# A change to a kernel

A Trainium2 kernel in raw Bass. Each change is traced through the code before it is run; then its result is given, and at the end why.

## The inputs

From the reference program:

~~~python
D_MODEL = 1024
BATCH = 1
SEQ = 256
DEPTH = 1
GRID_W = 64
CTX_LEN = 256
A_HEADS = 8
A_HEAD_DIM = 64
D_A = A_HEADS * A_HEAD_DIM
LORA_W = 64
LORA_A = 64
LORA_G = 128
B_HEADS = 8
B_HEAD_DIM = 64
D_B = B_HEADS * B_HEAD_DIM
WIN_H = 8
WIN_W = 16
N_EXPERTS = 16
N_GROUPS = 4
EXPERTS_PER_GROUP = N_EXPERTS // N_GROUPS
TOP_K = 2
D_EXPERT = 512
RMS_EPS = 1e-6
GN_EPS = 64e-5
IN_SPLITS = (D_A, D_A, D_A, 2 * LORA_W, 2 * LORA_A, LORA_G, D_B, D_B, D_B, D_MODEL, D_MODEL)
IN_COLS = sum(IN_SPLITS)
IN_OFFSETS = tuple(int(o) for o in np.cumsum(IN_SPLITS)[:-1])
DEPTH_2 = 2
HEAD_DIM = 64
Q_BLOCK = 128
MIX_W = 256
N_BRANCH = 4
SB_HEADS = 4
NSA_HEADS = 4
NSA_GATES = 3
CMP_LEN = 32
CMP_STRIDE = 16
SEL_LEN = 64
SEL_TOPK = 16
WINDOW = 512
RET_HEADS = 4
RET_CHUNK = 128
GLA_HEADS = 4
GLA_DK = 32
GLA_DV = 64
GLA_LOWRANK = 16
GLA_TAU = 16.0
GLA_CHUNK = 64
PEER_HEADS = 8
N_KEYS = 128
N_EXPERTS_2 = N_KEYS * N_KEYS
PEER_TOPK = 16
PEER_QDIM = 256
PEER_BLOCK = 128
LN_EPS = 1e-5
def setup_inputs(seed=0):
    out = dict(first_inputs(seed))
    for name, value in second_inputs(seed + 1).items():
        if name != "x":
            out[name + "_2"] = value
    return out
def setup_inputs(seed=0):
    import zlib
    import numpy as np
    out = dict(_drawn_inputs(seed))
    spreads = {}
    factors = {'rw_w_lora_b': 4.612,
     'rw_k_a': 3.291,
     'rw_ln_g': 3.457,
     'rw_ln_b': 5.805,
     'na_q_g': 6.798,
     'na_k_g': 8.0,
     'na_rpb': 3.301,
     'nsa_cmp_pos_2': 5.32,
     'ret_gn_g_2': 26.851,
     'ret_gn_b_2': 25.591,
     'gla_w_alpha_2': 4.84,
     'gla_b_alpha_2': 8.0,
     'gla_norm_g_2': 24.931,
     'nsa_cmp_wk_2': 3.187}
    for name, (base, spread) in spreads.items():
        noise = np.random.default_rng([zlib.crc32(name.encode()), seed]).standard_normal(out[name].shape)
        drawn = base * np.exp(spread * noise) if base else spread * noise
        out[name] = jnp.asarray(drawn.astype(out[name].dtype))
    for name, factor in factors.items():
        out[name] = (out[name] * factor).astype(out[name].dtype)
    return out
~~~

## The kernel

This version passes the check below. Parts that the changes do not touch are left out, as marked.

~~~python
from contextlib import ExitStack
import numpy as np
import concourse.bass as bass
from concourse import mybir
F32 = mybir.dt.float32
F32R = mybir.dt.float32r
U32 = mybir.dt.uint32
I32 = mybir.dt.int32
ALU = mybir.AluOpType
ACT = mybir.ActivationFunctionType
AX = mybir.AxisListType.X
P = 128
D = 1024
KT = D // P
SEQ = 256
CTX = 256
ALL = CTX + SEQ
TT = SEQ // P
TILE = 2048
RING = 6
COLUMNS = (slice(0, TILE // 2), slice(TILE // 2, TILE))
NH = 8
HD = 64
PAIRS = NH // 2
CH = 64
# ... lines 26 to 29 left out
D_EXP = 512
DECAY = float(np.exp(-0.5))
NEG = -1e30
class Stage:
    def __init__(self, nc, name):
        self.nc, self.name, self.sems, self.count = nc, name, {}, {}
    def __getitem__(self, what):
        if what not in self.sems:
            self.sems[what] = self.nc.alloc_semaphore(f"{self.name}_{what}")
            self.count[what] = 0
        return self.sems[what]
    def wait(self, eng, what, n):
        if n > 0:
            eng.wait_ge(self[what], n)
    def link(self, eng, ins, what):
        ins.then_inc(self[what], 1)
        self.count[what] += 1
        eng.wait_ge(self[what], self.count[what])
    def close(self):
        self.nc.clear_and_free_semaphores(list(self.sems.values()))
        self.nc.all_engine_barrier()
class Core:
    def __init__(self, nc, ctx):
        self.nc, self.ctx = nc, ctx
        self.bank = [ctx.enter_context(nc.psum_tensor(f"bank{i}", [P, 512], F32)) for i in range(8)]
        self.ring = ctx.enter_context(nc.sbuf_tensor("ring", [P, RING, TILE], F32))
    def keep(self, name, shape, dt=F32):
        return self.ctx.enter_context(self.nc.sbuf_tensor(name, shape, dt))
def constants_square():
    i, j = np.arange(P)[:, None], np.arange(P)[None, :]
    same = (i // CH) == (j // CH)
# ... lines 61 to 79 left out
SQUARE = list(constants_square())
EPS = [RMS_EPS, GN_EPS, LN_EPS, 1.0]
# ... lines 82 to 86 left out
def load_all(nc, name, pairs):
    S = Stage(nc, name)
    with nc.Block() as block:
        @block.sync
        def _(sp):
            for dst, src in pairs:
                sp.dma_start(dst, src).then_inc(S["loaded"], 16)
            sp.wait_ge(S["loaded"], 16 * len(pairs))
    S.close()
def product(pe, out, terms):
    for n, (lhsT, rhs) in enumerate(terms):
        ins = pe.matmul(out, lhsT, rhs, start=(n == 0), stop=(n == len(terms) - 1))
    return ins
def keep_busy(pe, C, out, n):
    for _ in range(n):
        pe.matmul(out, C.sq["ones"], C.wide, start=True, stop=True)
def split_product(pe, out, a, b, first, last):
    pe.matmul(out, a[0], b[0], start=first, stop=False)
    pe.matmul(out, a[0], b[1], start=False, stop=False)
    return pe.matmul(out, a[1], b[0], start=False, stop=last)
def split_high(S, act, pairs):
    for src, high, low in pairs:
        act.activation(high, src, ACT.Copy).then_inc(S["acts_high"], 1)
def split_low(S, dve, pairs):
    for n, (src, high, low) in enumerate(pairs):
        dve.wait_ge(S["acts_high"], n + 1)
        dve.tensor_tensor(low, src, high.bitcast(F32), ALU.subtract).then_inc(S["acts_low"], 1)
def split(C, name, pairs):
    S = Stage(C.nc, name)
    with C.nc.Block() as block:
        @block.scalar
        def _(act):
            split_high(S, act, pairs)
        @block.vector
        def _(dve):
            split_low(S, dve, pairs)
# ... lines 123 to 129 stand in the diff
    for j, job in enumerate(jobs):
        by.append("v" if job[9] is not None or (job[8] is None and j % 2) else "a")
    upto = {e: [sum(b == e for b in by[:j + 1]) for j in range(len(jobs))] for e in "av"}
    last = {job[0]: j + 1 for j, job in enumerate(jobs)}
    of_tile = [[j for j, job in enumerate(jobs) if job[0] == n] for n in range(len(tiles))]
    halves = [any(isinstance(jobs[j][4], tuple) for j in of_tile[n]) for n in range(len(tiles))]
    plain = [any(not isinstance(jobs[j][4], tuple) for j in of_tile[n]) for n in range(len(tiles))]
    nth = [sum(halves[:n]) for n in range(len(tiles))]
    split_at = [n for n in range(len(tiles)) if halves[n]]
# ... lines 139 to 145 stand in the diff
    with ExitStack() as local:
        w2 = local.enter_context(nc.sbuf_tensor(name + "_halves", [P, 2, 2, TILE], F32R)) if any(halves) else None
# ... lines 148 to 196 stand in the diff
                    n = split_at[i]
                    arrived(act, n)
                    if i >= 2:
# ... lines 200 to 210 stand in the diff
                    for j in of_tile[n]:
                        if by[j] == "a":
                            act.wait_ge(S["product"], j + 1)
                            act.activation(jobs[j][7], where(j), jobs[j][8] or ACT.Copy).then_inc(S["taken_by_act"], 1)
            @block.vector
            def _(dve):
                def low(i):
                    n = split_at[i]
                    for q, c in enumerate(COLUMNS):
                        dve.wait_ge(S["high"], 2 * i + q + 1)
# ... lines 221 to 231 stand in the diff
                    for j in of_tile[n]:
                        if by[j] == "v":
                            dve.wait_ge(S["product"], j + 1)
                            if jobs[j][9] is None:
                                ins = dve.tensor_copy(jobs[j][7], where(j))
# ... lines 237 to 347 stand in the diff
    S = Stage(nc, "heads")
    bank = C.bank
    kk = W["kk"]
    with ExitStack() as local:
        sb = lambda name, shape: local.enter_context(nc.sbuf_tensor(name, shape, F32))
        sq = sb("head_sq", [P, 10, 512])
        pick, back = Q["pick"], Q["back"]
        root1, root2 = sb("head_root1", [P, SEQ]), sb("head_root2", [P, SEQ])
        r1, r2 = root1[0:ROWS1, :], root2[0:ROWS2, :]
        wide = lambda a, n: a[:, 2 * n:2 * n + 2, :].rearrange("p a c -> p (a c)")
        with nc.Block() as block:
            @block.sync
            def _(sp):
                for dst, src in weights:
                    sp.dma_start(dst, src).then_inc(S["weights"], 16)
                sp.wait_ge(S["weights"], 16 * len(weights))
            @block.tensor
            def _(pe):
                for n in range(10):
                    pe.wait_ge(S["squares"], n + 1)
# ... lines 368 to 375 left out
                    if n in (5, 9):
                        ins.then_inc(S["sums"], 1)
                for n in range(10):
                    if n >= 6:
                        pe.wait_ge(S["taken"], n - 5)
                    pe.wait_ge(S["inverse1" if n < 6 else "inverse2"], 1)
                    for q in range(2):
                        b = 2 * n + q
                        rows, to = (root1[:, :], back[:, b, :]) if n < 6 else (root2[:, :], back[:, b - 12, :])
                        ins = pe.matmul(bank[2 + n % 6][:, q * SEQ:(q + 1) * SEQ], to, rows, start=True, stop=True)
                    ins.then_inc(S["back"], 1)
            @block.scalar
            def _(act):
                for n in range(10):
# ... lines 390 to 396 left out
                    act.activation(sq[:, n, :], src, ACT.Square).then_inc(S["squares"], 1)
                act.wait_ge(S["sums"], 1)
# ... lines 399 to 402 left out
                act.activation(r2, r2, ACT.Sqrt).then_inc(S["root2"], 1)
            @block.vector
            def _(dve):
                for root in (root1, root2):
                    dve.memset(root[:, :], 0.0).then_inc(S["blank"], 1)
# ... lines 408 to 430 left out
                        ins = dve.scalar_tensor_tensor(out=Z["kb"][:, p, :], in0=Z["kb"][:, p, :],
                                                       scalar=C.v["k_g"][:, p:p + 1], in1=src[:, :], op0=ALU.mult,
                                                       op1=ALU.mult)
# ... lines 434 to 438 left out
def delta(C, Z, W, B):
# ... lines 440 to 445 left out
    bank = C.bank
    def tile(n, d):
        return (1, 0, 3, 2)[n] if d else n
# ... lines 449 to 454 left out
    def cols(h):
# ... lines 456 to 472 left out
    turns = [(d, what) for d in range(2) for what in ("b", "k", "q")]
# ... lines 474 to 568 left out
                def taken(n):
                    if n < NG:
                        pe.wait_ge(S["power"], n + 1)
                    else:
                        pe.wait_ge(S["summed"], n - NG + 1)
# ... lines 574 to 685 left out
        def _(pool):
            for step in (2, 3):
                S = stages[step]
                pool.wait_ge(S["operands"], 2)
                if step > 2:
                    pool.wait_ge(stages[step - 1]["y_state"], 2)
                pool.tensor_copy(ZT[:, :, :, :], qr[:, :, :, P:2 * P]).then_inc(S["queries"], 1)
# ... lines 693 to 699 left out
            def gains(n):
                S = stages[n]
                for d in range(2):
                    act.wait_ge(S["al"], d + 1)
                    if n:
                        act.wait_ge(stages[n - 1]["operands"], d + 1)
                    for p in range(PAIRS):
                        ins = act.activation(W["a"][:, d, p, :], rate_bank(n, d)[:, p * P:(p + 1) * P], ACT.Sigmoid,
                                             bias=C.v["a0"][:, 4 * d + p:4 * d + p + 1])
                    ins.then_inc(S["a"], 1)
# ... lines 710 to 776 left out
                    dve.tensor_scalar(tmp[:, d, p, :], a[:, p, :], C.v["k_a"][:, p:p + 1],
                                      C.v["one_minus_k_a"][:, p:p + 1], ALU.mult, ALU.add).then_inc(S["rate"], 1)
# ... lines 779 to 904 left out
def head_norm(C, name, src, dst, eps, gain, shift, centred, nt=PAIRS, cols=SEQ):
    nc = C.nc
    S = Stage(nc, name)
    half = nt * cols // 512
    with ExitStack() as local:
        work = local.enter_context(nc.sbuf_tensor(name + "_w", [P, nt * cols], F32))
        root = local.enter_context(nc.sbuf_tensor(name + "_r", [P, nt * cols], F32))
# ... lines 912 to 915 left out
            def _(pe):
                if centred:
                    for i in range(half):
                        product(pe, C.bank[i][:, :], [(C.sq["head_ones"], s2[:, i * 512:(i + 1) * 512])])\
                            .then_inc(S["sum"], 1)
                for i in range(half):
                    pe.wait_ge(S["squares"], i + 1)
                    product(pe, C.bank[4 + i][:, :], [(C.sq["head_ones"], work[:, i * 512:(i + 1) * 512])])\
                        .then_inc(S["square_sum"], 1)
# ... lines 925 to 961 left out
    S = Stage(nc, "close")
    bank = C.bank
# ... lines 964 to 967 left out
    rk, vT, sq = Z["q"], Z["kb"][:, 0:2, :], Z["kb"][:, 2:4, :]
# ... lines 969 to 972 left out
        pick, back, root = sb("y_pick", [P, 12, ROWS1]), sb("y_back", [NH, PAIRS, P]), sb("y_root", [NH, SEQ])
        mh = sb("close_halves", [P, 2, KT, SEQ], F32R)
        w2 = sb("close_weights", [P, 4, 2, TILE // 2], F32R)
        rstd, acc = sb("close_rstd", [P, SEQ]), sb("close_squares", [P, SEQ])
# ... lines 977 to 1061 left out
                def high(p):
                    n = p // 2
                    if p % 2 == 0:
                        act.wait_ge(S[f"out{n}"], 16)
                    if p >= 4:
                        act.wait_ge(S["job"], p - 3)
                    act.activation(w2[:, p % 4, 0, :], out_tile(n)[:, COLUMNS[p % 2]], ACT.Copy).then_inc(S["high"], 1)
# ... lines 1069 to 1099 left out
                def low(p):
                    dve.wait_ge(S["high"], p + 1)
                    dve.tensor_tensor(w2[:, p % 4, 1, :], out_tile(p // 2)[:, COLUMNS[p % 2]],
                                      w2[:, p % 4, 0, :].bitcast(F32), ALU.subtract).then_inc(S["low"], 1)
# ... lines 1104 to 1183 left out
def na_attention(C, A, Z, Q, qn, kn, yb):
    nc = C.nc
    S = Stage(nc, "na")
    units = [(h, t) for h in range(NH) for t in range(TT)]
    N = len(units)
    scale = HD ** -0.5
    with ExitStack() as local:
        sb = lambda name, shape: local.enter_context(nc.sbuf_tensor(name, shape, F32))
        bias, mask = Q["bias"], Q["mask"]
# ... lines 1193 to 1198 left out
            def _(sp):
                for n, (h, t) in enumerate(units):
                    if n < 3:
                        continue
                    S.wait(sp, "biased", n - 2)
                    sp.dma_start(bias[:, n % 3, :], A["na_bias"][h, t]).then_inc(S[f"bias{n % 3}"], 16)
            @block.gpsimd
            def _(pool):
                for n, (h, t) in enumerate(units):
                    S.wait(pool, f"bias{n % 3}", 16 * (n // 3))
                    pool.tensor_tensor(bias[:, n % 3, :], bias[:, n % 3, :], mask[:, t, :], ALU.add)\
                        .then_inc(S["bias_masked"], 1)
# ... lines 1211 to 1290 left out
def moe(C, A, h2, rw, rb, xT, mod):
    nc = C.nc
    S = Stage(nc, "moe")
    SLOTS = 5
    PER = 4
    PASSES = SLOTS * PER
    HT = D_EXP // P
    KINDS = 6
    PIECE = TILE // 2
# ... lines 1300 to 1314 left out
    with ExitStack() as local:
# ... lines 1316 to 1318 left out
        pair = sb("r_pair", [P, TT, 4, 6])
# ... lines 1320 to 1327 left out
        at = sb("r_at", [P, TT])
        first = sb("r_first", [P, TT])
        over = sb("r_over", [P, TT])
# ... lines 1331 to 1335 left out
        rows = sb("r_rows", [P, PER * KINDS])
# ... lines 1337 to 1343 left out
        w2 = sb("moe_halves", [P, 4, 2, PIECE], F32R)
        silu = sb("silu", [P, D_EXP])
        hidden = sb("hidden", [P, D_EXP])
        hidT = sb("hidden_turned", [P, 2, D_EXP], F32R)
        work, mean, rstd, acc = h2, silu[:, 0:SEQ], silu[:, SEQ:2 * SEQ], hidden
        upA, upB, turn_bank, misc_bank = C.bank[0], C.bank[1], C.bank[2], C.bank[3]
        sums = lambda s, c: C.bank[4 + 2 * (s % 2) + c]
        with nc.Block() as block:
# ... lines 1352 to 1499 left out
                def high(p):
                    n, c = p // 2, p % 2
                    if c == 0:
                        act.wait_ge(S[arrival(n)[0]], arrival(n)[1])
                    if p >= 4:
                        act.wait_ge(S["piece"], p - 3)
                    act.activation(w2[:, p % 4, 0, :], C.ring[:, n % RING, COLUMNS[c]], ACT.Copy)\
                       .then_inc(S["high"], 1)
# ... lines 1508 to 1570 left out
            def _(dve):
                L = lambda ins: S.link(dve, ins, "vector")
                def low(p):
                    n, c = p // 2, p % 2
                    dve.wait_ge(S["high"], p + 1)
                    dve.tensor_tensor(w2[:, p % 4, 1, :], C.ring[:, n % RING, COLUMNS[c]],
                                      w2[:, p % 4, 0, :].bitcast(F32), ALU.subtract).then_inc(S["low"], 1)
# ... lines 1578 to 1603 left out
                both = lambda a, n: a.unsqueeze(1).broadcast_to([P, TT, n])
# ... lines 1605 to 1670 left out
                dve.tensor_scalar(place[:, :], rows[:, :], spill[:, 0:1], None, ALU.add).then_inc(S["place"], 1)
# ... lines 1672 to 1678 left out
                for k in range(KT):
                    dve.wait_ge(S["back"], k // 2 + 1)
                    dve.scalar_tensor_tensor(
                        out=xT[:, k, :], in0=C.bank[k // 2][:, (k % 2) * SEQ:(k % 2) * SEQ + SEQ],
                        scalar=m5[:, k:k + 1], in1=xT[:, k, :], op0=ALU.mult, op1=ALU.add).then_inc(S["x"], 1)
                    if k % 2:
                        for m in (k - 1, k):
                            if m:
                                dve.wait_ge(S["x"], m + 1)
                                S.wait(dve, "x_added", m - 1)
# ... lines 1689 to 1696 left out
                for b in range(1, KT // 2):
                    dve.wait_ge(S["x_squares"], b + 1)
                    S.wait(dve, "squares_added", b - 1)
                    dve.tensor_tensor(acc[:, :], acc[:, :] if b > 1 else flat(0), flat(2 * b), ALU.add)\
                       .then_inc(S["squares_added"], 1)
# ... lines 1702 to 1707 left out
def first_block(C, A, xT, consts):
    nc = C.nc
    with ExitStack() as outer:
        sb = lambda name, shape: outer.enter_context(nc.sbuf_tensor(name, shape, F32))
        mod = sb("mod", [P, 6 * KT, 2])
        g1 = sb("gain_x", [P, KT])
        gc = sb("gain_c", [P, KT])
        g2 = sb("gain_2", [P, KT])
        M = {"cond": sb("cond", [P, KT, 2]), "bias": sb("mod_bias", [P, 6 * KT])}
# ... lines 1717 to 1723 left out
        with ExitStack() as mid:
            sm = lambda name, shape: mid.enter_context(nc.sbuf_tensor(name, shape, F32))
            Z = {"r": sm("z_r", [P, PAIRS, SEQ]), "k": sm("z_k", [P, PAIRS, ALL]),
                 "v": sm("z_v", [P, 4, NH * HD]), "lw": sm("z_lw", [P, ALL]), "la": sm("z_la", [P, ALL]),
                 "lg": sm("z_lg", [P, SEQ]), "q": sm("z_q", [P, PAIRS, SEQ]), "kb": sm("z_kb", [P, PAIRS, ALL]),
                 "vb": sm("z_vb", [P, 4, NH * HD])}
            Q = {"pick": sm("head_pick", [P, 12, ROWS1]), "back": sm("head_back", [P, 12, P])}
            with ExitStack() as local:
                hs = local.enter_context(nc.sbuf_tensor("h1_halves", [P, 2, KT, ALL], F32R))
                h = (hs[:, 0, :, :], hs[:, 1, :, :])
                xc = Z["k"][:, :, :].rearrange("p a (b c) -> p (a b) c", c=CTX)
# ... lines 1735 to 1749 stand in the diff
                        for c, gain, q in sides:
# ... lines 1751 to 1756 stand in the diff
                            exact(k + 1)
                        dve.wait_ge(S["acts_exact"], k + 1)
                        dve.wait_ge(S["acts_high"], k + 1)
# ... lines 1760 to 1773 stand in the diff
                            dve.tensor_tensor_reduce(w, w, wide, 1.0, 0.0, ALU.mult, ALU.add, sums[:, m:m + 1])\
                               .then_inc(S["rest"], 1)
                    if i == MOD_REST:
                        dve.wait_ge(S["rest"], 2 * MOD_REST)
                        S.link(dve, dve.tensor_tensor(mod[:, a:, 0], sums[:, :], M["bias"][:, a:], ALU.add), "mod")
                        S.link(dve, dve.scalar_tensor_tensor(out=g2[:, :], in0=mod[:, 4 * KT:5 * KT, 0], scalar=1.0,
                                                             in1=C.v["norm2_g"], op0=ALU.add, op1=ALU.mult), "gain")
                jobs = []
                def turned(col, n, dst, lo, func=None):
# ... lines 1783 to 1791 left out
                turned(0, 512, per(Z["r"], PAIRS), CTX)
                turned(512, 512, per(Z["k"], PAIRS), 0)
                straight(1024, 512, Z["v"])
                turned(1536, 128, [Z["lw"][:, :]], 0, ACT.Tanh)
                turned(1664, 128, [Z["la"][:, :]], 0)
                turned(1792, 128, [Z["lg"][:, :]], CTX, ACT.Sigmoid)
                turned(2048, 512, per(Z["q"], PAIRS), CTX)
# ... lines 1799 to 1807 stand in the diff
                     "a": sl("w_a", [P, 2, PAIRS, P]), "sig": sl("w_sig", [P, 2, NH * HD]),
                     "y": Z["vb"][:, :, :].rearrange("p a (b c) -> p (a b) c", c=SEQ)
                                          .rearrange("p (d a) c -> p d a c", d=2),
                     "wb": sl("lora_w", [P, NH * HD]), "ab": sl("lora_a", [P, NH * HD]),
                     "w0": sl("w0", [P, NH * HD])}
                Q.update(bias=sl("na_bias", [P, 3, SEQ]), mask=sl("na_mask", [P, TT, SEQ]))
                head_scales(C, A, Z, W, Q, [(W["wb"][:, :], A["rw_w_lora_b"]), (W["ab"][:, :], A["rw_a_lora_b"]),
# ... lines 1815 to 1842 left out
TOPK = 16
# ... lines 1844 to 1851 left out
def mixers(C, A, l_, v2, V, xT, mg, o, spare):
    nc = C.nc
    S = Stage(nc, "mix")
    GATES = 13
    TS = MIX_AHEAD
    JOBS = 2 * TILES2
    STRAIGHT = (2, 5, 8, 11)
    scale = HD ** -0.5
    units = [(t, h) for t in range(TT) for h in range(H4)]
    N = len(units)
    NC = N_CMP
    NCH = SEQ // CH
    dk = 32
    bank = C.bank
    branch = [o[:, 2 * i:2 * i + 2, :] for i in range(4)]
    flat = lambda a: a[:, :, :].rearrange("p a t -> p (a t)")
    rows = lambda h: slice(HD * (h % 2), HD * (h % 2) + HD)
    half = lambda i: slice(CH * i, CH * i + CH)
    with ExitStack() as local:
        sb = lambda name, shape, dt=F32: local.enter_context(nc.sbuf_tensor("x_" + name, shape, dt))
        Z = {n: sb(n, [P, 2, SEQ]) for n in ("sq", "sk", "sv", "rq", "rk", "rv", "rg", "gv", "gr", "nq", "nk", "nvx")}
# ... lines 1873 to 1875 left out
        xh = sb("halves", [P, 2, KT, SEQ], F32R)
        w2 = sb("weights", [P, 4, 2, TILE // 2], F32R)
# ... lines 1878 to 1892 left out
        la = sb("gla_log", [P, TT, P])
        lt = sb("gla_tmp", [P, SEQ])
        last = sb("gla_last", [P, NCH])
        up = sb("gla_update", [P, MIX])
# ... lines 1897 to 1909 left out
        root = {2: Z["rv"], 3: Z["gv"]}
        by = ["av"[j % 2] for j in range(JOBS)]
        nth = [by[:j + 1].count(by[j]) for j in range(JOBS)]
# ... lines 1913 to 1949 left out
            def _(pool):
                pool.wait_ge(S["out_v"], nth[9])
                pool.dma_start(Z["nk"][half(1), 0, :], Z["nk"][half(0), 0, :]).then_inc(S["doubled"], 16)
                pool.dma_start(Z["nk"][half(0), 1, :], Z["nk"][half(1), 1, :]).then_inc(S["doubled"], 16)
                pool.wait_ge(S["o"], 1)
                pool.wait_ge(S["stick_w"], 4)
                pool.dma_start(dec, A["ret_decay"]).then_inc(S["decay"], 16)
# ... lines 1957 to 2111 left out
                def turn(n):
                    pe.wait_ge(S["probs"], 2 * n + 2)
                    if n:
                        pe.wait_ge(S["turned_out"], n)
                    for k in range(4):
                        ins = pe.transpose(bank[6][:, k * P:(k + 1) * P], sc[:, n % 2, k * P:(k + 1) * P], C.sq["ident"])
                    ins.then_inc(S["turned"], 1)
# ... lines 2119 to 2156 left out
                def high(p):
                    n, c = p // 2, p % 2
                    if c == 0 and n >= TS:
                        act.wait_ge(S[f"loaded{n % TS}"], 16 * (n // TS))
                    if p >= 4:
                        act.wait_ge(S["job"], 2 * (n - 2) + 2 if n - 2 in STRAIGHT else p - 3)
                    act.activation(w2[:, p % 4, 0, :], C.ring[:, n % TS, COLUMNS[c]], ACT.Copy).then_inc(S["high"], 1)
# ... lines 2164 to 2306 left out
                def low(p):
                    n, c = p // 2, p % 2
                    dve.wait_ge(S["high"], p + 1)
                    dve.tensor_tensor(w2[:, p % 4, 1, :], C.ring[:, n % TS, COLUMNS[c]],
                                      w2[:, p % 4, 0, :].bitcast(F32), ALU.subtract).then_inc(S["low"], 1)
# ... lines 2312 to 2493 left out
def merge_peer(C, A, l_, V, x1, mg, o, zh, spare):
    nc = C.nc
    S = Stage(nc, "peer")
    NB = 4
    PAIR = KT // 2
    bank = C.bank
# ... lines 2500 to 2514 left out
    wide = lambda c: slice(c * 512, (c + 1) * 512)
# ... lines 2516 to 2523 left out
    with ExitStack() as local:
# ... lines 2525 to 2528 left out
        over = sb("uv_rows", [P, 6, TILE])
# ... lines 2530 to 2534 left out
        rstd = sb("norm_rstd", [P, TT])
# ... lines 2536 to 2554 left out
        acts = sb("peer_act", [P, 2, TOPK])
# ... lines 2556 to 2574 left out
        with nc.Block() as block:
# ... lines 2576 to 2754 left out
                    act.activation(pieces[p][:, 0, :], branch_tile(C, n)[:, COLUMNS[p % 2]], ACT.Copy).then_inc(S["high"], 1)
# ... lines 2756 to 2875 left out
            def _(dve):
# ... lines 2877 to 2882 left out
                def low(p):
                    dve.wait_ge(S["high"], p + 1)
                    dve.tensor_tensor(pieces[p][:, 1, :], branch_tile(C, NB + p // 2)[:, COLUMNS[p % 2]],
                                      pieces[p][:, 0, :].bitcast(F32), ALU.subtract).then_inc(S["low"], 1)
# ... lines 2887 to 3006 left out
                def combine(t):
                    dve.wait_ge(S["sums"], (t + 1) * PH * TOPK)
                    for c in range(2):
                        cols = slice(c * 512, (c + 1) * 512)
# ... lines 3011 to 3015 left out
                    S.link(dve, dve.tensor_tensor(mean[:, t:t + 1], total[:, t, 0:1], total[:, t, 1:2], ALU.add), "both")
# ... lines 3017 to 3030 left out
                for q, (g, i, j0, size) in enumerate(groups):
# ... lines 3032 to 3048 left out
                    dve.wait_ge(S["inverse"], g + 1)
# ... lines 3050 to 3073 left out
def layer(C, A, l_, xT):
    nc = C.nc
    with ExitStack() as outer:
# ... lines 3077 to 3079 left out
        V = {name: v2[:, at:at + n] for name, (at, n) in VEC2_AT.items()}
        with ExitStack() as mid:
            sm = lambda name, shape: mid.enter_context(nc.sbuf_tensor(name, shape, F32))
# ... lines 3083 to 3096 left out
def build(nc, A, out):
    with ExitStack() as ctx:
        C = Core(nc, ctx)
        square = C.keep("square", [P, len(SQUARE), P])
        C.sq = {k: square[:, i, :] for i, k in enumerate(SQUARE)}
        C.wide = square[:, 0:4, :].rearrange("p a c -> p (a c)")
        epst = C.keep("eps", [P, len(EPS)])
        C.eps = [epst[:, i:i + 1] for i in range(len(EPS))]
        C.masks = C.keep("masks", [P, 5, CH])
        vec = C.keep("vec", [P, VEC_COLS])
        C.v = {}
# ... lines 3108 to 3115 stand in the diff
        with nc.Block() as block:
            @block.sync
            def _(sp):
                sp.dma_start(out, xT[:, :, :]).then_inc(S["out"], 16)
                sp.wait_ge(S["out"], 16)
        S.close()
VEC = [("norm1_g", 8), ("norm2_g", 8), ("k_k", 4), ("k_a", 4), ("one_minus_k_a", 4), ("a0", 8), ("r_k", 4),
       ("ln_g", 4), ("ln_b", 4), ("q_g", 4), ("k_g", 4), ("lnin_g", 8), ("lnin_b", 8)]
VEC_AT, VEC_COLS = {}, 0
# ... lines 3125 to 3129 left out
def tiled(w, cols):
    K, N = w.shape
    return np.ascontiguousarray(w.reshape(K // P, P, N // cols, cols).transpose(2, 1, 0, 3)
                                .reshape(N // cols, P, K // P * cols))
def turn(x):
    return np.ascontiguousarray(x.T.reshape(-1, P, x.shape[0]).transpose(1, 0, 2))
def window_bias(rpb):
    W, rows = 64, SEQ // 64
# ... lines 3138 to 3147 left out
def lay_out(I):
    f = {k: np.asarray(v) for k, v in I.items()}
    A = {}
# ... lines 3151 to 3155 left out
    vec = {"norm1_g": f["norm1_g"][0], "norm2_g": f["norm2_g"][0], "k_k": f["rw_k_k"][0], "k_a": f["rw_k_a"][0],
# ... lines 3157 to 3160 left out
    for name, (at, n) in VEC_AT.items():
# ... lines 3162 to 3167 left out
    A["mod_w"] = tiled(f["mod_w"][0], 256)
# ... lines 3169 to 3171 left out
    A["cond_row"] = np.ascontiguousarray(np.tile(f["c"][0][None], (P, 1)))
    w = f["w_in"][0]
    A["w_in"] = tiled(np.concatenate([w[:, :1920], np.zeros((D, 128), np.float32), w[:, 1920:]], 1), 256)
    head = np.arange(P)[:, None] // HD == np.arange(ROWS1)[None, None, :] - 2 * np.arange(12)[:, None, None]
# ... lines 3176 to 3198 left out
    halves = lambda a: np.ascontiguousarray(a.reshape(TT, P, SEQ).transpose(1, 0, 2).reshape(P, TT * SEQ))
# ... lines 3200 to 3216 left out
    cols = lambda a, n: w[:, :, a:a + n]
# ... lines 3218 to 3238 left out
        for name, (at, n) in VEC2_AT.items():
# ... lines 3240 to 3246 left out
    arrays, A = {}, {}
    for name, a in lay_out(inputs).items():
        arrays[f"in_{name}"] = a
        A[name] = nc.dram_tensor(f"in_{name}", a.shape, mybir.dt.from_np(a.dtype), kind="ExternalInput").ap()
# ... lines 3251 to 3255 left out
~~~

## The check

Each version is built for the chip and then run in the instruction-level simulator with its race detector on. The run must end, and the outputs must be finite and agree with the reference within bounds. A version can fail by a data race, a semaphore race, a deadlock, NaN or inf, wrong values, a read of memory that it has not written, or a refusal by the build. The simulator fills memory that was never written with NaN and refuses most reads of bytes that still belong to an earlier tile.

## Change 1, to the kernel above

~~~diff
--- before.py
+++ after.py
@@ -123,7 +123,7 @@
     S.close()
 def channel_tiles(src, halves):
     return [(src[:, k, :], halves[:, 0, k, :], halves[:, 1, k, :]) for k in range(KT)]
-def linear(C, name, tiles, jobs, kt=KT, extra=None, pairs=(), ahead=(), lead=None, loaded=0, ring=RING, beside=None):
+def linear(C, name, tiles, jobs, kt=KT, extra=None, ahead=(), lead=None, head=None, ring=RING, beside=None):
     nc = C.nc
     S = Stage(nc, name)
     by = []
@@ -139,7 +139,7 @@
     out_of = {"a": "taken_by_act", "v": "taken_by_dve"}
     NB = 8
     def arrived(eng, n):
-        S.wait(eng, f"loaded{n % ring}", 16 * (n // ring + (n % ring >= loaded)))
+        S.wait(eng, f"loaded{n % ring}", 16 * (n // ring + 1))
     def where(j):
         _, _, cols, turned, _, _, n, _, _, _ = jobs[j]
         return C.bank[j % NB][0:cols if turned else n, 0:n if turned else cols]
@@ -148,49 +148,48 @@
         with nc.Block() as block:
             @block.sync
             def _(sp):
+                head[0](S, sp)
                 for n, src in enumerate(tiles):
                     old = n - ring
-                    if n < loaded:
-                        continue
-                    if old >= 0:
+                    if old < 0:
+                        sp.wait_ge(S["mod_product"], MOD_AT[n])
+                    else:
                         if halves[old]:
                             S.wait(sp, "low", nth[old] + 1)
                         if plain[old]:
                             S.wait(sp, "product", last[old])
                     sp.dma_start(C.ring[:, n % ring, :], src).then_inc(S[f"loaded{n % ring}"], 16)
-                    if beside is not None:
-                        beside[0](S, sp, n)
+                    beside[0](S, sp, n)
                 for dst, src in ahead:
                     sp.dma_start(dst, src).then_inc(S["ahead"], 16)
                 S.wait(sp, "ahead", 16 * len(ahead))
             @block.tensor
             def _(pe):
+                def term(j, k):
+                    tile, c0, cols, turned, acts, t0, n, _, _, _ = jobs[j]
+                    w = [w2[:, nth[tile] % 2, i, :].rearrange("p (k c) -> p k c", k=kt)[:, k, c0:c0 + cols]
+                         for i in range(2)]
+                    x = [acts[i][:, k, t0:t0 + n] for i in range(2)]
+                    a, b = (w, x) if turned else (x, w)
+                    return split_product(pe, where(j), a, b, k == 0, k == kt - 1)
+                head[1](S, pe)
                 at = -1
-                keep_busy(pe, C, C.bank[NB - 1][:, :], 3)
-                S.wait(pe, "acts_low", len(pairs))
-                for j, (tile, c0, cols, turned, acts, t0, n, _, _, _) in enumerate(jobs):
+                for js in [of_tile[0]] + [[j] for j in range(len(of_tile[0]), len(jobs))]:
+                    tile = jobs[js[0]][0]
                     if tile != at:
                         at = tile
                         arrived(pe, tile)
-                        if halves[tile]:
-                            pe.wait_ge(S["low"], nth[tile] + 1)
-                    if j >= NB:
-                        S.wait(pe, out_of[by[j - NB]], upto[by[j - NB]][j - NB])
+                        pe.wait_ge(S["low"], nth[tile] + 1)
+                    for j in js:
+                        if j >= NB:
+                            S.wait(pe, out_of[by[j - NB]], upto[by[j - NB]][j - NB])
                     for k in range(kt):
-                        if j == 0 and lead is not None:
+                        if not tile:
                             pe.wait_ge(S["acts_low"], k + 1)
-                        if isinstance(acts, tuple):
-                            w = [w2[:, nth[tile] % 2, i, :].rearrange("p (k c) -> p k c", k=kt)[:, k, c0:c0 + cols]
-                                 for i in range(2)]
-                            x = [acts[i][:, k, t0:t0 + n] for i in range(2)]
-                            a, b = (w, x) if turned else (x, w)
-                            ins = split_product(pe, where(j), a, b, k == 0, k == kt - 1)
-                        else:
-                            w = C.ring[:, tile % ring, :].rearrange("p (k c) -> p k c", k=kt)[:, k, c0:c0 + cols]
-                            x = acts[:, k, t0:t0 + n]
-                            a, b = (w, x) if turned else (x, w)
-                            ins = pe.matmul(where(j), a, b, start=(k == 0), stop=(k == kt - 1))
-                    ins.then_inc(S["product"], 1)
+                        for j in js:
+                            ins = term(j, k)
+                            if k == kt - 1:
+                                ins.then_inc(S["product"], 1)
             @block.scalar
             def _(act):
                 def high(i):
@@ -200,11 +199,9 @@
                         act.wait_ge(S["product"], last[split_at[i - 2]])
                     for c in COLUMNS:
                         act.activation(w2[:, i % 2, 0, c], C.ring[:, n % ring, c], ACT.Copy).then_inc(S["high"], 1)
-                split_high(S, act, pairs)
-                if split_at:
-                    high(0)
-                if lead is not None:
-                    lead[0](S, act)
+                head[2](S, act)
+                high(0)
+                lead[0](S, act)
                 for n in range(len(tiles)):
                     if halves[n] and nth[n] + 1 < len(split_at):
                         high(nth[n] + 1)
@@ -221,11 +218,9 @@
                         ins = dve.tensor_tensor(w2[:, i % 2, 1, c], C.ring[:, n % ring, c],
                                                 w2[:, i % 2, 0, c].bitcast(F32), ALU.subtract)
                     ins.then_inc(S["low"], 1)
-                split_low(S, dve, pairs)
-                if split_at:
-                    low(0)
-                if lead is not None:
-                    lead[1](S, dve)
+                head[3](S, dve)
+                low(0)
+                lead[1](S, dve)
                 for n in range(len(tiles)):
                     if halves[n] and nth[n] + 1 < len(split_at):
                         low(nth[n] + 1)
@@ -237,111 +232,111 @@
                             else:
                                 ins = dve.tensor_tensor(jobs[j][7], where(j), jobs[j][9], ALU.mult)
                             ins.then_inc(S["taken_by_dve"], 1)
-                    if beside is not None:
-                        beside[1](S, dve, n)
+                    beside[1](S, dve, n)
                 if extra is not None:
                     S.wait(dve, "taken_by_act", upto["a"][-1])
                     S.wait(dve, "taken_by_dve", upto["v"][-1])
                     extra(S, dve)
     S.close()
 MOD_FIRST = 8
+MOD_PLACE = (0, 1, 2, 3, 4, 5, 2, 3)
+MOD_AT = (1, 2, 7, 8)
 MOD_REST = 16
 W_IN = 22
 W_RING = 4
-def opening(C, A, consts, mod, M, g1, gc, xT, xc, xn, square):
-    nc = C.nc
-    S = Stage(nc, "opening")
-    early = 4
-    ones = C.sq["ones"]
-    both = lambda a, k: a[:, k % 4, :]
-    with ExitStack() as local:
-        row = local.enter_context(nc.sbuf_tensor("mod_rows", [2, MOD_FIRST * 256], F32))
-        rstd = local.enter_context(nc.sbuf_tensor("x_rstd", [P, ALL], F32))
-        with nc.Block() as block:
-            @block.sync
-            def _(sp):
-                def tile(n):
-                    if n >= RING:
-                        sp.wait_ge(S["product"], n - RING + 1)
-                    sp.dma_start(C.ring[:, n % RING, :], A["mod_w"][n]).then_inc(S[f"loaded{n % RING}"], 16)
-                for dst, src in ((M["cond"][:, :, :], A["cond"]), (M["bias"][:, :], A["mod_b"]),
-                                 (M["wide"], A["cond_row"])):
-                    sp.dma_start(dst, src).then_inc(S["small"], 16)
-                for n in range(early):
-                    tile(n)
-                sp.dma_start(xc[:, :, :], A["ctxT"]).then_inc(S["x"], 16)
-                for dst, src in consts:
-                    sp.dma_start(dst, src).then_inc(S["consts"], 16)
-                for n in range(early, MOD_FIRST):
-                    tile(n)
-                for n in list(range(MOD_FIRST - RING, RING)) + list(range(MOD_FIRST - RING)):
-                    sp.wait_ge(S["product"], n + 1 if n >= MOD_FIRST - RING else n + RING + 1)
-                    src = A["w_in"][n] if n < W_RING else A["mod_rows"][n - W_RING]
-                    sp.dma_start(C.ring[:, n, :], src).then_inc(S["ahead"], 16)
-                sp.wait_ge(S["ahead"], 16 * RING)
-            @block.tensor
-            def _(pe):
-                def tile(n):
-                    pe.wait_ge(S[f"loaded{n % RING}"], 16 * (n // RING + 1))
-                    S.wait(pe, "row", n - 3)
-                    w = C.ring[:, n % RING, :].rearrange("p (k c) -> p k c", k=KT)
-                    product(pe, C.bank[n % 4][0:2, 0:256], [(M["cond"][:, k, :], w[:, k, :]) for k in range(KT)])\
-                        .then_inc(S["product"], 1)
-                pe.wait_ge(S["silu"], 1)
-                for n in range(5):
-                    tile(n)
-                for k in range(KT):
-                    pe.wait_ge(S["squares"], 2 * (k + 1))
-                    ins = pe.matmul(C.bank[5][:, :], ones, both(square, k), start=(k == 0), stop=(k == KT - 1))
-                    ins.then_inc(S["square_sum"], 1)
-                for n in range(5, MOD_FIRST):
-                    tile(n)
-                for m in range(2 * MOD_FIRST):
-                    pe.wait_ge(S["row"], m // 2 + 1)
-                    ins = pe.transpose(C.bank[4][:, 2 * m:2 * m + 2], row[:, m * P:(m + 1) * P], C.sq["ident"][0:2, 0:2])
-                ins.then_inc(S["turned"], 1)
-            @block.scalar
-            def _(act):
-                act.wait_ge(S["small"], 48)
-                act.activation(M["cond"][:, :, :], M["cond"][:, :, :], ACT.Silu).then_inc(S["silu"], 1)
-                act.activation(M["wide"], M["wide"], ACT.Silu).then_inc(S["silu"], 1)
-                def rows(n):
-                    act.wait_ge(S["product"], n + 1)
-                    act.activation(row[:, n * 256:(n + 1) * 256], C.bank[n % 4][0:2, 0:256], ACT.Copy)\
-                       .then_inc(S["row"], 1)
-                for n in range(3):
-                    rows(n)
-                act.wait_ge(S["x"], 16)
-                act.wait_ge(S["consts"], 16 * len(consts))
-                for k in range(KT):
-                    if k >= 4:
-                        act.wait_ge(S["square_sum"], k - 3)
-                    act.activation(both(square, k)[:, 0:CTX], xc[:, k, :], ACT.Square).then_inc(S["squares"], 1)
-                    act.activation(both(square, k)[:, CTX:ALL], xT[:, k, :], ACT.Square).then_inc(S["squares"], 1)
-                    if k == 2:
-                        rows(3)
-                        rows(4)
-                act.wait_ge(S["square_sum"], KT)
-                act.activation(rstd[:, :], C.bank[5][:, :], ACT.Sqrt, scale=1.0 / D, bias=C.eps[0]).then_inc(S["root"], 1)
-                for n in range(5, MOD_FIRST):
-                    rows(n)
-            @block.vector
-            def _(dve):
-                dve.wait_ge(S["consts"], 16 * len(consts))
-                S.link(dve, dve.tensor_scalar(C.v["one_minus_k_a"], C.v["k_a"], -1.0, 1.0, ALU.mult, ALU.add), "k_a")
-                dve.wait_ge(S["root"], 1)
-                S.link(dve, dve.reciprocal(rstd[:, :], rstd[:, :]), "inverse")
-                for k in range(KT):
-                    dve.tensor_tensor(xn[:, k, 0:CTX], xc[:, k, :], rstd[:, 0:CTX], ALU.mult).then_inc(S["xn"], 1)
-                    dve.tensor_tensor(xn[:, k, CTX:ALL], xT[:, k, :], rstd[:, CTX:ALL], ALU.mult).then_inc(S["xn"], 1)
-                dve.wait_ge(S["turned"], 1)
-                n = 2 * MOD_FIRST
-                S.link(dve, dve.tensor_tensor(mod[:, 0:n, :], C.bank[4][:, 0:2 * n].rearrange("p (m c) -> p m c", c=2),
-                                              M["bias"][:, 0:n].unsqueeze(2).broadcast_to([P, n, 2]), ALU.add), "mod")
+def opening(C, A, consts, mod, M, g1, gc, xT, xc, xn, T):
+    early, late = consts
+    HALF = MOD_FIRST // 2
+    order = [(n + HALF) % MOD_FIRST for n in range(MOD_FIRST)]
+    row, rstd, acc, cond, squares = T["row"], T["rstd"], T["acc"], T["cond"], T["squares"]
+    side = lambda i: slice(64 * i, 64 * i + 64)
+    def loads(S, sp):
+        for dst, src in ((M["cond"][:, :, :], A["cond"]), (M["bias"][:, :], A["mod_b"])):
+            sp.dma_start(dst, src).then_inc(S["small"], 16)
+        sp.dma_start(xc[:, :, :], A["ctxT"]).then_inc(S["x"], 16)
+        for dst, src in early:
+            sp.dma_start(dst, src).then_inc(S["x"], 16)
+        for n, t in enumerate(order):
+            if n >= RING:
+                sp.wait_ge(S["mod_product"], MOD_PLACE[n] + 1)
+            sp.dma_start(C.ring[:, MOD_PLACE[n], :], A["mod_w"][t]).then_inc(S[f"mod_loaded{n}"], 16)
+    def sums(S, pe):
+        def tile(n):
+            pe.wait_ge(S[f"mod_loaded{n}"], 16)
+            S.wait(pe, "mod_row", n - 3)
+            w = C.ring[:, MOD_PLACE[n], :].rearrange("p (k c) -> p k c", k=KT)
+            for k in range(KT):
+                ins = pe.matmul(C.bank[n % 4][side(k % 2), 0:256], cond[:, k, :], w[:, k, :], start=(k < 2),
+                                stop=(k >= KT - 2))
+            ins.then_inc(S["mod_product"], 1)
+        def turn(n):
+            pe.wait_ge(S["mod_row"], n + 1)
+            for i in range(2):
+                at = 2 * (n % HALF) + i
+                ins = pe.matmul(C.bank[4 + n // HALF][:, 2 * at:2 * at + 2], row[:, (2 * n + i) * P:(2 * n + i + 1) * P], T["pair"],
+                                start=True, stop=True)
+            ins.then_inc(S["turned"], 1)
+        pe.wait_ge(S["silu"], 1)
+        tile(0)
+        tile(1)
+        pe.wait_ge(S["squares_added"], KT - 1)
+        pe.matmul(C.bank[6][:, :], C.sq["ones"], acc, start=True, stop=True).then_inc(S["square_sum"], 1)
+        for n in range(2, MOD_FIRST):
+            tile(n)
+            if n == 2:
+                pe.wait_ge(S["pair"], 1)
+            turn(n - 2)
+        turn(MOD_FIRST - 2)
+        turn(MOD_FIRST - 1)
+    def rows(S, act):
+        def taken(n):
+            act.wait_ge(S["mod_product"], n + 1)
+            act.activation(row[:, n * 256:(n + 1) * 256], C.bank[n % 4][:, 0:256], ACT.Copy).then_inc(S["mod_row"], 1)
+        act.wait_ge(S["small"], 32)
+        act.wait_ge(S["cleared"], 1)
+        act.activation(cond[:, :, 0:2], M["cond"][:, :, :], ACT.Silu).then_inc(S["silu"], 1)
+        act.wait_ge(S["x"], 16 * (len(early) + 1))
+        for k in range(KT):
+            if k >= 4:
+                act.wait_ge(S["squares_added"], max(k - 4, 1))
+            act.activation(squares[:, k % 4, 0:CTX], xc[:, k, :], ACT.Square).then_inc(S["squares"], 1)
+            act.activation(squares[:, k % 4, CTX:ALL], xT[:, k, :], ACT.Square).then_inc(S["squares"], 1)
+        act.activation(T["table"], C.eps[3], ACT.Sqrt).then_inc(S["table"], 1)
+        taken(0)
+        taken(1)
+        act.wait_ge(S["square_sum"], 1)
+        act.activation(rstd, C.bank[6][:, :], ACT.Sqrt, scale=1.0 / D, bias=C.eps[0]).then_inc(S["root"], 1)
+        for n in range(2, MOD_FIRST):
+            taken(n)
+    def gains(S, dve):
+        dve.memset(cond, 0.0).then_inc(S["cleared"], 1)
+        dve.wait_ge(S["x"], 16 * (len(early) + 1))
+        S.link(dve, dve.tensor_scalar(C.v["one_minus_k_a"], C.v["k_a"], -1.0, 1.0, ALU.mult, ALU.add), "k_a")
+        dve.tensor_tensor(T["pair"], C.sq["ident"][:, 0:2], C.sq["ident"][:, 64:66], ALU.add).then_inc(S["pair"], 1)
+        for k in range(1, KT):
+            dve.wait_ge(S["squares"], 2 * (k + 1))
+            S.wait(dve, "squares_added", k - 1)
+            dve.tensor_tensor(acc, acc if k > 1 else squares[:, 0, :], squares[:, k % 4, :], ALU.add)\
+               .then_inc(S["squares_added"], 1)
+        dve.wait_ge(S["root"], 1)
+        S.link(dve, dve.reciprocal(rstd, rstd), "inverse")
+        for k in range(KT):
+            dve.tensor_tensor(xn[:, k, 0:CTX], xc[:, k, :], rstd[:, 0:CTX], ALU.mult).then_inc(S["xn"], 1)
+            dve.tensor_tensor(xn[:, k, CTX:ALL], xT[:, k, :], rstd[:, CTX:ALL], ALU.mult).then_inc(S["xn"], 1)
+        for i, at in enumerate((MOD_FIRST, 0)):
+            dve.wait_ge(S["turned"], HALF * (i + 1))
+            dve.tensor_tensor(mod[:, at:at + MOD_FIRST, :],
+                              C.bank[4 + i][:, 0:2 * MOD_FIRST].rearrange("p (m c) -> p m c", c=2),
+                              M["bias"][:, at:at + MOD_FIRST].unsqueeze(2).broadcast_to([P, MOD_FIRST, 2]), ALU.add)\
+               .then_inc(S["shifts"], 1)
+            if not i:
+                dve.wait_ge(S["shifts"], 1)
                 for q, gain in ((0, g1), (1, gc)):
                     dve.scalar_tensor_tensor(out=gain[:, :], in0=mod[:, KT:2 * KT, q], scalar=1.0, in1=C.v["norm1_g"],
-                                             op0=ALU.add, op1=ALU.mult).then_inc(S["gain"], 1)
-        S.close()
+                                             op0=ALU.add, op1=ALU.mult).then_inc(S["first_gain"], 1)
+        dve.wait_ge(S["shifts"], 2)
+        dve.wait_ge(S["first_gain"], 2)
+    return loads, sums, rows, gains
 ROWS1, ROWS2 = 3 * NH, 2 * NH
 def head_scales(C, A, Z, W, Q, weights):
     nc = C.nc
@@ -1735,15 +1730,24 @@
                 xn = gates[:, :, :].rearrange("p (k a) c -> p k (a c)", k=KT)
                 wide = M["wide"] = yab[:, 0:4, :].rearrange("p a c -> p (a c)")
                 sums = local.enter_context(nc.sbuf_tensor("mod_sums", [P, 2 * MOD_REST], F32))
-                square = Z["vb"]
-                opening(C, A, consts, mod, M, g1, gc, xT, xc, xn, square)
+                turns = local.enter_context(nc.sbuf_tensor("mod_pair", [P, 2], F32))
+                table = local.enter_context(nc.sbuf_tensor("root_table", [P, 1], F32))
+                T = {"row": Z["kb"][:, :, :].rearrange("p a c -> p (a c)"), "rstd": Z["lw"][:, :], "acc": Z["la"][:, :],
+                     "cond": Z["q"][:, 0:2, :].rearrange("p a (k c) -> p (a k) c", c=64), "squares": Z["vb"],
+                     "pair": turns[:, :], "table": table[:, :]}
+                head = opening(C, A, consts, mod, M, g1, gc, xT, xc, xn, T)
                 sides = ((slice(0, CTX), gc, 1), (slice(CTX, ALL), g1, 0))
                 def lead_high(S, act):
+                    act.wait_ge(S["shifts"], 2)
+                    act.wait_ge(S["first_gain"], 2)
+                    act.wait_ge(S["xn"], 2 * KT)
                     for k in range(KT):
                         for c, gain, q in sides:
                             ins = act.activation(h[0][:, k, c], xn[:, k, c], ACT.Identity, scale=gain[:, k:k + 1],
                                                  bias=mod[:, k:k + 1, q])
                         ins.then_inc(S["acts_high"], 1)
+                    act.wait_ge(S["wide"], 16)
+                    act.activation(wide, wide, ACT.Silu).then_inc(S["silu"], 1)
                 def lead_low(S, dve):
                     tmp = Z["v"]
                     def exact(k):
@@ -1751,6 +1755,7 @@
                             ins = dve.tensor_scalar(tmp[:, k % 4, c], xn[:, k, c], gain[:, k:k + 1], mod[:, k:k + 1, q],
                                                     ALU.mult, ALU.add)
                         ins.then_inc(S["acts_exact"], 1)
+                    dve.wait_ge(S["xn"], 2 * KT)
                     exact(0)
                     for k in range(KT):
                         if k + 1 < KT:
@@ -1760,14 +1765,19 @@
                         dve.tensor_tensor(h[1][:, k, :], tmp[:, k % 4, :], h[0][:, k, :].bitcast(F32), ALU.subtract)\
                            .then_inc(S["acts_low"], 1)
                 def rest_load(S, sp, n):
-                    i = n - 3
-                    if 2 <= i < MOD_REST:
-                        sp.wait_ge(S["rest"], 2 * (i - 1))
+                    if n == 1:
+                        sp.dma_start(wide, A["cond_row"]).then_inc(S["wide"], 16)
+                    for i in (0, 1) if n == 3 else (n - 3,):
+                        if n < 3 or n == 4 or i >= MOD_REST:
+                            continue
+                        S.wait(sp, "rest", 2 * (i - 1))
                         sp.dma_start(C.ring[:, W_RING + i % 2, :], A["mod_rows"][i]).then_inc(S[f"rest{i % 2}"], 16)
                 def rest_dots(S, dve, n):
                     i, a = n - 1, 2 * MOD_FIRST
+                    if i == 0:
+                        dve.wait_ge(S["silu"], 2)
                     if 0 <= i < MOD_REST:
-                        S.wait(dve, f"rest{i % 2}", 16 * (i // 2))
+                        dve.wait_ge(S[f"rest{i % 2}"], 16 * (i // 2 + 1))
                         for q in range(2):
                             w = C.ring[:, W_RING + i % 2, q * D:(q + 1) * D]
                             m = 2 * i + q
@@ -1799,9 +1809,9 @@
                 turned(2560, 512, per(Z["kb"], PAIRS), 0)
                 straight(3072, 512, Z["vb"])
                 turned(3584, 2048, per(gates, 2 * KT), CTX, ACT.Sigmoid)
-                linear(C, "w_in", [A["w_in"][i] for i in range(W_IN)], jobs, lead=(lead_high, lead_low), loaded=W_RING,
-                       ring=W_RING, beside=(rest_load, rest_dots),
-                       ahead=[(Q["pick"][:, :, :], A["head_pick"]), (Q["back"][:, :, :], A["head_back"])])
+                linear(C, "w_in", [A["w_in"][i] for i in range(W_IN)], jobs, lead=(lead_high, lead_low), head=head, ring=W_RING,
+                       beside=(rest_load, rest_dots),
+                       ahead=consts[1] + [(Q["pick"][:, :, :], A["head_pick"]), (Q["back"][:, :, :], A["head_back"])])
             with ExitStack() as local:
                 sl = lambda name, shape: local.enter_context(nc.sbuf_tensor(name, shape, F32))
                 W = {"kk": C.ring[:, 5, :].rearrange("p (a c) -> p a c", a=PAIRS),
@@ -3108,8 +3118,9 @@
         for name, (at, n) in VEC_AT.items():
             C.v[name] = vec[:, at:at + n]
         xT = C.keep("xT", [P, KT, SEQ])
-        consts = [(square[:, :, :], A["square"]), (epst[:, :], A["eps"]), (C.masks[:, :, :], A["masks"]),
-                  (vec[:, :], A["vec"]), (xT[:, :, :], A["xT"])]
+        consts = ([(xT[:, :, :], A["xT"]), (square[:, 0:2, :], A["square"][:, 0:2, :]), (epst[:, :], A["eps"]),
+                   (vec[:, :], A["vec"])],
+                  [(square[:, 2:, :], A["square"][:, 2:, :]), (C.masks[:, :, :], A["masks"])])
         first_block(C, A, xT, consts)
         second_block(C, A, xT)
         S = Stage(nc, "end")
~~~

### Trace

1. Hunks in the diff's order.
   - `linear` loses `pairs` and `loaded` and gains `head`. `arrived` always waits `16 * (n // ring + 1)`.
   - The sync body runs `head[0]`, then gates the first four ring loads with `mod_product` and `MOD_AT`.
   - The PE body runs `head[1]`, then the jobs of tile 0 interleaved over k. `keep_busy` and the plain-matmul branch go.
   - Scalar and vector bodies run `head[2]`/`head[3]`, then `high(0)`/`low(0)`, then `lead`.
   - `opening` becomes four closures over buffers `T` (kb, lw, la, q, vb, two tiny tensors), banks 0-6 and ring slots 0-5.
   - `lead_high`, `lead_low`, `rest_load` and `rest_dots` gain waits. The `wide` load and its Silu move here.
   - The `linear` call passes `head` and adds `consts[1]` to `ahead`. `consts` splits into early and late.

2. Ring slots in the head. `MOD_PLACE = (0,1,2,3,4,5,2,3)`. n=6 goes to slot 2 after `mod_product` >= 3, so tile 2 is finished. n=7 goes to slot 3 after >= 4. Then `w_in` tile 0 waits 1, tile 1 waits 2, tile 2 waits 7 (n=6 was the last reader of slot 2) and tile 3 waits 8. Each MOD tile has its own semaphore `mod_loaded{n}`. Slots 4 and 5 are next written by `rest_load` at n=3, after the same queue waited for 8. Every reuse follows its last reader.

3. Steady ring. Tile n >= 4 waits `low` >= nth[n-4]+1. `low` itself waits for both `high` pieces, so both readers of the slot are past. PE reads `w2`, not the ring. Only one DMA per `loaded{s}` is in flight, so multiples of 16 are unambiguous.

4. Mod matmuls. `cond` is Z["q"][:,0:2,:] cut into 8 blocks of 64 columns. DVE clears it, then Scalar waits `cleared` and writes columns 0:2, and PE waits `silu` >= 1. Output is `bank[n % 4][side(k % 2), 0:256]`: 64 rows at partition 0 or 64, legal column starts. `start=(k < 2)` gives one start per half. Does the k=1 start destroy the k=0 partial sum? The Trainium skill's PSUM page says that on trn2 the clearing covers only the quadrants written, and these halves are different quadrants. The last terms are k=6 and k=7, and the increment is on k=7. TensorE matmuls complete in program order, so the copy of all 128 partitions sees both halves, every row written.

5. Bank reuse. `tile(4)` reuses bank 0 after `mod_row` >= 1; `tile(7)` reuses bank 3 after >= 4. `turn(n)` reads row chunk n after `mod_row` >= n+1. `pair` is ident columns 0:2 plus 64:66, so output column c is row[c]+row[64+c], the sum of even and odd k. The other rows are zero times finite values. Row width is 8*256 = 2048, exactly kb's 4*512.

6. Placement of results. `order` is 4,5,6,7,0,1,2,3. Turns 0-3 fill bank 4 columns 0-15, the chunks 8-15 of `mod`; turns 4-7 fill bank 5, chunks 0-7. The vector loop uses `at` = 8 with bank 4 after `turned` >= 4, then 0 with bank 5 after >= 8. PE has moved to bank 5 when bank 4 is read. `gain` reads `mod[:, 8:16]` after `shifts` >= 1. `M["bias"]` has no direct DVE wait, but `turned` follows `silu`, which follows `small` >= 32.

7. Squares. Act at k=4 and 5 waits `squares_added` >= 1, at k=6 waits 2, at k=7 waits 3. Slots 0 and 1 are both read by the add of k=1; slot 2 by add 2, slot 3 by add 3. Adds wait `squares` >= 2(k+1) and their own previous add. PE waits 7 and sums into bank 6. Only seven adds exist (k=1..7), matching `KT - 1`.

8. Deadlock through the head. Act: silu, squares, taken 0 and 1, wait `square_sum`. PE: tiles 0 and 1, wait `squares_added` 7, sum, tile 2, turn 0. DVE: seven adds, wait `root`, xn, wait `turned`. Sync needs only `mod_product`. PE tile 2 waits for no row, and turn 0 needs `mod_row` 1, already given. `tile(7)` needs row 4, turn 7 needs row 8, and Act waits for nothing but products by then. No cycle.

9. Handover to the jobs. Do banks 0-6 still have readers when jobs 0-7 start without a bank wait? PE passed `turn(7)`, so `mod_row` = 8 and banks 0-3 are read. Job 0 waits `acts_low` >= 1, which DVE gives only after its waits `shifts` >= 2 and `root`; that covers banks 4, 5 and 6. Bank 7 is fresh.

10. Aliased buffers. lw (`rstd`), la (`acc`), q (`cond`), kb (`row`), vb (`squares`), k (`xc`) and v (`tmp`) are outputs of jobs. No output is taken before `product` >= 1, and that needs `acts_low` = 8 for tile 0 and all earlier PE work. DVE waited `xn` = 16 before `exact(0)`, so `rstd` and `xc` reads are complete; `acc` was read by the earlier PE sum. `lead_high` itself waits `xn`, `shifts` and `first_gain`.

11. Interleaved tile 0. `js` is `of_tile[0]`, and different j use different banks, so the starts at k=0 do not clear each other. At k=7 each job increments `product` in j order, matching `last` and `upto`. `not tile` holds only for tile 0; later tiles follow the eighth `acts_low`. The remaining list starts at `len(of_tile[0])`, right when jobs are in tile order, which the printed calls (0, 512, 1024, ...) give.

12. Rest stream. Sync n=1 loads `wide`; Act waits `wide` 16, applies Silu, `silu` = 2; DVE at i=0 waits 2. Loads 0 and 1 go out at n=3, n=4 is skipped, and n=5 loads i=2 after `rest` >= 2. Last: n=18 loads i=15 after `rest` >= 28. DVE dots i=15 at its n=16; sync n=18 needs `low` of tile 14, issued in DVE's n=13. Dots 13 are done at n=14. No cycle, and each `rest` slot waits `16 * (i // 2 + 1)`.

13. Constants. The early set is xT, square 0:2, eps and vec: five `x` completions with xc, and the waits use `16 * (len(early) + 1)` = 80. Readers of square in this stage are `ones` and `ident`. Their positions are in `constants_square`, left out; nothing printed puts them beyond index 1. `C.wide` over 0:4 is no longer read here because `keep_busy` went. Masks and the other squares land through `ahead`, waited 64 before the block ends.

14. Names and space. Head semaphores (`mod_product`, `mod_loaded`, `mod_row`, `first_gain`, `shifts`) do not collide with `product`, `loaded`, `gain` or `mod`. Two tiny tensors are added next to `linear`'s 32 KiB, while the 10 KiB of `opening` goes. Other callers of `linear` are not printed; the unconditional `head[0]` would break one without a head.

15. No fault was found. The riskiest new access is the job writes to banks 4-6 and the aliased Z buffers with no bank wait; `pe.wait_ge(S["acts_low"], k + 1)` behind DVE's `shifts` and `xn` waits closes it. Remaining doubt is the unseen order of `SQUARE` and unseen callers. The forecast is a pass.

Verdict before the run: it passes the check (chance of passing: 86 in 100).

### Result

The version passed the check. It also gave the right result on a Trainium2 chip.

## Why change 1 passed

A near version failed with a data race:

~~~text
RaceCondition: Single-core race (core 0)
WRITE(ring) without proper synchronization with prior op WRITE(ring) that updates w_in_rest1 to 16, but this WRITE only waited on w_in_rest1 >= 0. Both are SDMA packets (numbered per (queue, engine) ring, over the whole run, in the order their producers registered them): prior is packets on HWDGE queue of SP (qSPDynamicHW) engines 0,1,2,3,4,5,6,7,8,9,10,11,12,13,14,15 (#21 on engine 0); current is packets on HWDGE queue of SP (qSPDynamicHW) engines 0,1,2,3,4,5,6,7,8,9,10,11,12,13,14,15 (#23 on engine 0): same ring (engine 0), but no packet from #21 up to (not including) #23 carries DMB or WB,  [cut]
[cut]
~~~

From that version to this one:

~~~diff
--- before.py
+++ after.py
@@ -1769,5 +1769,5 @@
                         sp.dma_start(wide, A["cond_row"]).then_inc(S["wide"], 16)
                     for i in (0, 1) if n == 3 else (n - 3,):
-                        if not 0 <= i < MOD_REST:
+                        if n < 3 or n == 4 or i >= MOD_REST:
                             continue
                         S.wait(sp, "rest", 2 * (i - 1))
~~~

The easiest place to break is `rest_load`, which fills ring slots `W_RING + i % 2` beside the `w_in` tiles. The call at n=3 issues i=0 and i=1 together, and n=4 must then issue nothing, because `n - 3` is 1 again. The line `if n < 3 or n == 4 or i >= MOD_REST:` skips it. From n=5 on, i=2 waits `rest` >= 2, i=3 waits 4, and i=15 waits 28, so both dots on the slot's old data are done. Each dot also waited for that slot's earlier load to land.

The near version had `if not 0 <= i < MOD_REST:`. At n=4 it let i=1 through a second time. `S.wait(sp, "rest", 2 * (i - 1))` is then a wait for 0, which issues nothing, so slot 5 is written twice with no order. The message fits: a ring WRITE against the prior WRITE that takes `w_in_rest1` to 16, having waited for >= 0. Packets #21 and #23 on one ring leave one packet between them, likely `w_in` tile 4.

The deciding rule is the Trainium skill's DMA page: a DMA's write is not ordered after an earlier DMA's write by sharing its engine or queue; only the completion semaphore orders the two. The message applies the same rule. The first loads of slots 4 and 5 are covered by the queue's earlier wait for `mod_product` 8.

The trace in hindsight. The forecast was right. Step 12 decided it: loads 0 and 1 go out at n=3, "n=4 is skipped", and i=2 waits `rest` >= 2. Recounted, i=15 at n=18 waits 28, and each slot's dots wait `16 * (i // 2 + 1)`. Step 2 covers the slots' first reuse. One detail of step 1 is false: `rest_load` gains no wait, since `S.wait(sp, "rest", 2 * (i - 1))` asks for the same counts as the old `wait_ge` for i >= 2 and issues nothing for i=0 and i=1, the two `mod_rows` loads it gains. Step 12 states the skip without saying that n=4 would repeat i=1 with no wait, and step 15 ranks banks 4-6 and the aliased buffers as riskiest instead. Step 13 rested on the unprinted order of `SQUARE`, and step 14 left unseen callers of `linear` open; the pass settles both for this build.

To carry over. When a prefetch loop issues two loads in one trip, list the index of each following trip and check that none repeats an index whose wait count is zero or less, since issue order on one queue does not order a DMA's write after an earlier DMA's write.
